# A change to a kernel

A Trainium2 kernel in Tile. Each change is traced through the code before it is run; then its result is given, and at the end why.

## The inputs

From the reference program:

~~~python
D_MODEL = 2048
BATCH = 1
SEQ = 512
DEPTH = 1
DEC_BATCH = 8
DEC_SEQ = 4
PAST_LEN = 2048
PAGE_SIZE = 128
N_META = 16
WINDOW = 128
BLOCK = 128
A_HEADS = 16
A_KV_HEADS = 4
A_GROUP = A_HEADS // A_KV_HEADS
A_HEAD_DIM = 64
A_ROT_DIM = A_HEAD_DIM // 4
A_ROPE_THETA = 500000.0
A_WIDTH = A_HEADS * A_HEAD_DIM
A_KV_WIDTH = A_KV_HEADS * A_HEAD_DIM
R_HEADS = 8
R_KEY_DIM = 128
R_VAL_DIM = 256
R_QK_WIDTH = R_HEADS * R_KEY_DIM
R_V_WIDTH = R_HEADS * R_VAL_DIM
R_ROPE_THETA = 10000.0
R_CHUNK = 128
EPS = 1e-6
GN_EPS = 1e-5
NEG_INF = -1e30
SPLITS = (A_WIDTH, A_KV_WIDTH, A_KV_WIDTH, A_WIDTH, R_QK_WIDTH, R_QK_WIDTH, R_V_WIDTH, R_V_WIDTH, D_MODEL, D_MODEL)
SPLIT_POINTS = tuple(int(s) for s in np.cumsum(SPLITS)[:-1])
IN_WIDTH = sum(SPLITS)
kernel_name = "hybrid_swa_sink_retention_meta_step"
_first_inputs = setup_inputs
_narrow_inputs = setup_inputs
~~~

The reference program's inputs, by name, type and shape:

~~~text
x_prompt: float32 [1, 512, 2048]
x_sample: float32 [8, 4, 2048]
cache_win_k: float32 [1, 8, 128, 4, 64]
cache_win_v: float32 [1, 8, 128, 4, 64]
state_ret: float32 [1, 8, 8, 128, 256]
meta_tokens: float32 [16, 2048]
norm_gain: float32 [1, 2048]
w_in: float32 [1, 2048, 12800]
q_norm_gain: float32 [1, 64]
k_norm_gain: float32 [1, 64]
attn_sinks: float32 [1, 16]
ret_gn_gain: float32 [1, 2048]
ret_gn_bias: float32 [1, 2048]
w_branch_attn: float32 [1, 1024, 2048]
w_branch_ret: float32 [1, 2048, 2048]
w_out: float32 [1, 2048, 2048]
~~~

## The kernel

This version passes the check below. Parts that the changes do not touch are left out, as marked.

~~~python
from contextlib import ExitStack
import numpy as np
import concourse.bass as bass
import concourse.tile as tile
from concourse import mybir
from concourse._compat import with_exitstack
F32 = mybir.dt.float32
F32R = mybir.dt.float32r
AF = mybir.ActivationFunctionType
ALU = mybir.AluOpType
AX = mybir.AxisListType
P = 128
D = 2048
NK = 16
SEQ = 512
NS = 32
NM = 16
TF = 560
TC = 544
NEG = -1e30
RH = 8
LG = np.log(1.0 - np.exp(np.linspace(np.log(1.0 / 32), np.log(1.0 / 512), RH))).astype(np.float32)
C_QA, C_KA, C_VA, C_ZA = 0, 1024, 1280, 1536
C_QR, C_KR, C_VR, C_ZR, C_GA, C_GR = 2560, 3584, 4608, 6656, 8704, 10752
def rope_angles(pos, rot, theta):
    half = rot // 2
    arg = np.float32(-np.log(theta) * 2.0) * np.arange(half, dtype=np.float32) / np.float32(rot)
    inv = np.exp(arg.astype(np.float64))
    ang = pos.astype(np.float32)[:, None] * inv.astype(np.float32)[None, :]
    a = ang.astype(np.float64)
    return np.cos(a).astype(np.float32), np.sin(a).astype(np.float32)
def shape_tables():
    f = np.float32
    t = {}
    t["c_ident"] = np.eye(P, dtype=f)
    pos = np.concatenate([16 + np.arange(SEQ), 2048 + np.tile(np.arange(4), 8), np.arange(NM)])
    pad = np.zeros(5 * P, np.int64)
    pad[:TF] = pos
    c, s = rope_angles(pad, 16, 500000.0)
    cc = np.concatenate([c, c], 1).reshape(5, P, 16).transpose(1, 0, 2)
    ss = np.concatenate([-s, s], 1).reshape(5, P, 16).transpose(1, 0, 2)
    t["c_arope"] = np.ascontiguousarray(np.stack([cc, ss], 1)).reshape(P, 160)
    c, s = rope_angles(pos, 128, 10000.0)
    t["c_rcos"] = np.ascontiguousarray(np.concatenate([c, c], 1).T)
    t["c_rsin"] = np.ascontiguousarray(np.concatenate([s, -s], 1).T)
    q = np.arange(P)[:, None]
    j = np.arange(P)[None, :]
    t["c_mask"] = np.concatenate(
        [np.where(j > q, 0, NEG), np.zeros((P, NM)), np.where(j <= q, 0, NEG), np.zeros((P, NM))],
        1).astype(f)
    sm = np.full((8, P, 176), NEG, f)
    for b in range(8):
        for g in range(4):
            for r in range(32):
                row = 32 * g + r
                tt = r % 4
                if r >= 16:
                    sm[b, row] = 0
                    continue
                sm[b, row, :128] = np.where(np.arange(128) > tt, 0, NEG)
                sm[b, row, 128 + 4 * b:128 + 4 * b + tt + 1] = 0
                sm[b, row, 160:176] = 0
    t["c_smask"] = sm
    sel = np.zeros((16, P), f)
    for g in range(4):
        for r in range(16):
            sel[4 * g + r // 4, 32 * g + r] = 1
    t["c_sel"] = sel
    lg = LG.astype(np.float64)
    ks = 128.0 ** -0.5
    rel = np.arange(P)[None, :] - np.arange(P)[:, None]
    dec = np.where(rel[None] >= 0, np.exp(np.maximum(rel, 0)[None] * lg[:, None, None]), 0.0) * ks
    qd = np.exp((np.arange(P)[None, :] + 1.0) * lg[:, None])
    t["c_dec"] = dec.astype(f)
    t["c_qdec"] = qd.astype(f)
    sd = np.zeros((RH, P, P), np.float64)
    for b in range(8):
        for t1 in range(4):
            for t2 in range(t1 + 1):
                col = 32 * (b % 4) + 4 * (b // 4) + t1
                for r in range(3):
                    sd[:, 32 * r + 4 * b + t2, col] = np.exp((t1 - t2) * lg) * ks
    t["c_sdec"] = sd.astype(f)
    wk = np.zeros((P, 2, RH), np.float64)
    wk[:, 0] = np.exp((127.0 - np.arange(P))[:, None] * lg[None]) * ks
    wk[:96, 1] = np.exp((3.0 - np.arange(96) % 4)[:, None] * lg[None]) * ks
    wk[96:112, 1] = np.exp((15.0 - np.arange(16))[:, None] * lg[None]) * ks
    mb = ((np.arange(P)[:, None] % 32) // 4 == np.arange(8)[None, :]) & (np.arange(P) < 96)[:, None]
    t["c_small"] = np.concatenate([wk.reshape(P, 16), mb], 1).astype(f)
    return t
TABLES = shape_tables()
@with_exitstack
def hybrid_step(ctx: ExitStack, tc: tile.TileContext, A, O):
    nc = tc.nc
    NSLOT = 45
    NLATE = 35
    NRAW = 6
    NSPL = 4
    W_AHEAD = 3
    NACT = 3
    LAG = 2
    D2, D3, D4, DQ = 3, 5, 4, 7
    ctx.enter_context(tc.manual_schedule())
    const = ctx.enter_context(tc.tile_pool(name="const", bufs=1))
    slotp = ctx.enter_context(tc.tile_pool(name="slotp", bufs=NSLOT))
    spl = ctx.enter_context(tc.tile_pool(name="spl", bufs=4))
    k4 = ctx.enter_context(tc.tile_pool(name="k4", bufs=6))
    sm = ctx.enter_context(tc.tile_pool(name="sm", bufs=3))
    dram = ctx.enter_context(tc.tile_pool(name="dram", bufs=1, space=bass.MemoryType.DRAM))
    st_setup, st_att, st_ret = ExitStack(), ExitStack(), ExitStack()
    pmain = ctx.enter_context(tc.tile_pool(name="pmain", bufs=2, space=bass.MemoryType.PSUM))
    psetup = st_setup.enter_context(tc.tile_pool(name="psetup", bufs=4, space=bass.MemoryType.PSUM))
    att = st_att.enter_context(tc.tile_pool(name="att", bufs=1))
    pools = {}
    def slot(dt=F32, name="slot"):
        return slotp.tile([P, TF], dt, tag="slot", name=name)
    def t4(dt=F32, name="t4"):
        return k4.tile([P, 1024], dt, tag="k4", name=name)
    def psb(name="psb"):
        return pools["side"].tile([P, 512], F32, tag="ps", name=name)
    def psmain(name="pm"):
        return pmain.tile([P, 2, 512], F32, tag="pm", name=name)
    def cst(shape, name, src=None, dt=F32):
        t = const.tile(shape, dt, name=name)
        if src is not None:
            nc.sync.dma_start(t, src)
        return t
    def tr(out, in_, n=P):
        nc.tensor.transpose(out, in_, ident[:n, :n])
    def split(hi, lo, src, eng=nc.vector):
        nc.scalar.activation(out=hi, in_=src, func=AF.Copy)
        eng.tensor_tensor(out=lo, in0=src, in1=hi.bitcast(F32), op=ALU.subtract)
    def r3(ap, n):
        return ap.rearrange("p (a n) -> p a n", n=n)
    a_scr = dram.tile([8, P, TC], F32, name="a_scr")
    m_scr = dram.tile([NK, P, TC], F32, name="m_scr")
    g_scr = dram.tile([NK, P, TC], F32, name="g_scr")
    r_scr = dram.tile([NK, P, TC], F32, name="r_scr")
    s_scr = dram.tile([NK, P, TC], F32, name="s_scr")
    nhalf = cst([P, 16], "nhalf")
    nc.gpsimd.memset(nhalf, -0.5)
    ss = cst([P, 5, 4], "xss")
    nc.gpsimd.memset(ss, 0.0)
    xparts = [[] for _ in range(5)]
    xp = A["x_prompt"][0].rearrange("(i p) d -> i p d", p=P)
    def load_x(i, cs=range(4)):
        for c in cs:
            t = slot(name="xin")
            nc.sync.dma_start(t[:, :512], xp[i][:, c * 512:c * 512 + 512])
            xparts[i].append(t[:, :512])
    ident = const.tile([P, P], F32, name="ident")
    gains_r = const.tile([48, P], F32, name="gains_r")
    def load_ext():
        xparts[4] = []
        for c in range(2):
            t = t4(name="xext")
            cs = slice(c * 1024, c * 1024 + 1024)
            nc.sync.dma_start(t[0:NS], A["x_sample"].rearrange("b t d -> (b t) d")[:, cs])
            nc.sync.dma_start(t[NS:48], A["meta_tokens"][:, cs])
            xparts[4] += [t[:48, :512], t[:48, 512:1024]]
    def rsqrt(out, in_, scale, eps, n):
        p = in_.shape[0]
        nc.vector.tensor_scalar(out=out, in0=in_, scalar1=scale, scalar2=eps, op0=ALU.mult, op1=ALU.add)
        nc.gpsimd.tensor_tensor(out=out, in0=out, in1=nhalf[:p, :n], op=ALU.pow)
    gains = cst([P, 48], "gains")
    xrs = cst([P, 5], "xrs")
    rrow = cst([P, TF], "rrow")
    ones = cst([P, P], "ones")
    nc.gpsimd.memset(ones, 1.0)
    def sq(i, c):
        n = P if i < 4 else 48
        junk = att.tile([P, 512], F32, name="xjunk", bufs=2)
        x = xparts[i][c]
        if c % 2 == 0:
            nc.scalar.activation(out=junk[:n, :512], in_=x, func=AF.Square, accum_out=ss[:n, i, c:c + 1])
        else:
            nc.vector.scalar_tensor_tensor(out=junk[:n, :512], in0=x, scalar=1.0, in1=x, op0=ALU.mult,
                                           op1=ALU.mult, accum_out=ss[:n, i, c:c + 1])
    def rstd_side():
        dg = slot(name="diag")
        nc.vector.tensor_tensor(out=r3(dg[:, :512], P), in0=ident.unsqueeze(1).to_broadcast([P, 4, P]),
                                in1=xrs[:, 0:4].unsqueeze(2).to_broadcast([P, 4, P]), op=ALU.mult)
        nc.vector.tensor_scalar(out=dg[:48, 512:], in0=ident[:48, :48], scalar1=xrs[:48, 4:5], scalar2=None, op0=ALU.mult)
        yield 4
        pr = psb("prow"), psb("prowx")
        nc.tensor.matmul(pr[0], ones, dg[:, :512])
        nc.tensor.matmul(pr[1][:, :48], ones[:48], dg[:48, 512:])
        nc.scalar.activation(out=rrow[:, :512], in_=pr[0], func=AF.Copy)
        nc.scalar.activation(out=rrow[:, 512:], in_=pr[1][:, :48], func=AF.Copy)
    XH, XL = [], []
    def make_x(k, half):
# ... lines 192 to 194 left out
        px = psetup.tile([P, 512], F32, tag="px", name="px")
        c0, c1 = (0, 256) if half == 0 else (256, TF)
        for i in ((0, 1) if half == 0 else (2, 3, 4)):
            n = P if i < 4 else 48
            o = i * P - c0
            tr(px[:, o:o + n], xparts[i][k // 4][:, (k % 4) * P:(k % 4) * P + P], n)
        h, l = XH[k][:, c0:c1], XL[k][:, c0:c1]
        g = gains[:, k:k + 1]
        nc.scalar.activation(out=h, in_=px[:, :c1 - c0], func=AF.Copy, scale=g)
        nc.vector.scalar_tensor_tensor(out=l, in0=px[:, :c1 - c0], scalar=g, in1=h.bitcast(F32),
                                       op0=ALU.mult, op1=ALU.subtract)
    def start(j0, j1):
        load_x(0)
        nc.sync.dma_start(ident, A["c_ident"])
        for i, nm in enumerate(("norm_gain", "ret_gn_gain", "ret_gn_bias")):
            nc.sync.dma_start(gains_r[16 * i:16 * i + 16], A[nm].rearrange("o (k p) -> (o k) p", p=P))
        load_x(1, range(0, 2))
        run_load(j0, 0)
        load_x(1, range(2, 4))
        run_load(j0, 1)
        load_x(2)
        load_ext()
        load_x(3)
        run_load(j1, 0)
        run_load(j1, 1)
        for t, src in late_loads:
            nc.sync.dma_start(t, src)
        for c in range(4):
            sq(0, c)
        pg = psetup.tile([P, 512], F32, tag="px", name="pg")
        tr(pg[:, :48], gains_r, 48)
        nc.vector.tensor_copy(gains, pg[:, :48])
        for k in range(3):
            make_x(k, 0)
        run_split(j0, 0)
        plan = ({1: "10 11", 4: "12 13", 12: "20", 13: "21", 14: "22", 15: "23"},
                {1: "40 41", 3: "42 43", 6: "30", 8: "31", 10: "32", 12: "33"})
        j0.cuts = ((0, 256), (256, TF))
        for k in range(NK):
            if k + 3 < NK:
                make_x(k + 3, 0)
            for o in plan[0].get(k, "").split():
                sq(int(o[0]), int(o[1]))
            if k >= LAG:
                run_mm(j0, k - LAG, (0,))
            if k in (1, 5, 8):
                run_split(j0, {1: 1, 5: 2, 8: 3}[k])
        for k in range(3):
            make_x(k, 1)
            if k < LAG:
                run_mm(j0, k + NK - LAG, (0,))
        for k in range(NK):
            run_mm(j0, k, (1,))
            if k + 3 < NK:
                make_x(k + 3, 1)
            for o in plan[1].get(k, "").split():
                sq(int(o[0]), int(o[1]))
            if k % 4 == 3:
                run_split(j1, k // 4, nc.gpsimd)
        nc.vector.tensor_reduce(out=xrs, in_=ss, axis=AX.X, op=ALU.add)
        rsqrt(xrs, xrs, 1.0 / D, 1e-6, 5)
        st_setup.close()
        pools["side"] = ctx.enter_context(tc.tile_pool(name="pside", bufs=4, space=bass.MemoryType.PSUM))
        side_add(rstd_side(), 12)
        j0.evac(None)
    late_loads = []
    def lcst(shape, name, src, pool=const):
        t = pool.tile(shape, F32, name=name)
        late_loads.append((t, src))
        return t
# ... lines 265 to 267 left out
    qkg = att.tile([P, 2, 1, 64], F32, name="qkg")
    late_loads.append((qkg[:, 0], A["q_norm_gain"].unsqueeze(0).to_broadcast([P, 1, 64])))
    late_loads.append((qkg[:, 1], A["k_norm_gain"].unsqueeze(0).to_broadcast([P, 1, 64])))
    sinkb = lcst([P, 16], "sinkb", A["attn_sinks"].to_broadcast([P, 16]))
    sinkr = att.tile([P, 1], F32, name="sinkr")
    sel = lcst([16, P], "sel", A["c_sel"], pool=att)
    sinkc = lcst([16, 1], "sinkc", A["attn_sinks"].rearrange("o h -> h o"), pool=att)
    class Job:
        def __init__(self, w, c0, nk, rhs, n, evac, pre=None, need=None, kdone=None):
            self.w, self.c0, self.nk, self.rhs, self.n, self.evac = w, c0, nk, rhs, n, evac
            self.pre, self.need, self.kdone, self.cuts = pre, need, kdone, None
            self.ps, self.raw = None, None
            self.nsteps = nk // 4
    class Pair:
        STEPS = ((1, 0, True), (6, 1, True), (5, 2, True), (7, 1, False), (2, 0, False), (4, 1, False), (3, 2, False))
        nsteps = 7
        count = [0]
        def __init__(self, w, c0, nk, rhs, n, evac, pre=None, need=None):
            self.w, self.c0, self.nk, self.rhs, self.n, self.evac = w, c0, nk, rhs, n, evac
            self.pre, self.need = pre, need
            self.raw, self.wsp = {}, {}
            self.y = None
    pair_banks = []
    def pair_load(job, q):
        f, k = ((0, 0), (1, 0), (1, 1), (0, 1))[q]
        kh = job.nk // 2
        t = t4(name="wraw")
        wv = job.w[k * kh * P:(k + 1) * kh * P, job.c0 + f * P:job.c0 + f * P + P].rearrange("(k p) c -> p k c", p=P)
        nc.sync.dma_start(r3(t[:, :kh * P], P), wv)
        job.raw[q] = t[:, :kh * P]
    def wsum(out, a, b):
        nc.vector.tensor_tensor(out=out, in0=a, in1=b, op=ALU.add)
    def pair_sum(job, s):
        n = job.nk // 2 * P
        r = job.raw
        if s == 0:
            r["x"] = t4(name="wsum")[:, :n]
            wsum(r["x"], r[0], r[1])
        elif s == 1:
            wsum(r[0], r["x"], r[2])
        elif s == 2:
            wsum(r[1], r[1], r[2])
        elif s == 3:
            wsum(r[0], r[0], r[3])
    def pair_split(job, s):
        n = job.nk // 2 * P
        r = job.raw
        if s == 0:
            pair_sum(job, 0)
        src = r[0] if s < 2 else r.pop({2: 1, 3: "x", 4: 3, 5: 2, 6: 0}[s])
        hi, lo = (spl.tile([P, 1024], F32R, tag="spl", name="wspl")[:, :n] for _ in range(2))
        split(hi, lo, src)
        job.wsp[s] = r3(hi, P), r3(lo, P)
        pair_sum(job, s + 1)
    def pair_step(job, s):
        if s == 0:
            if not pair_banks:
                for i in range(2):
                    t = psmain(name=f"pp{i}")
                    pair_banks.extend(t[:, q] for q in range(2))
            c = 3 * Pair.count[0]
            Pair.count[0] += 1
            job.ps = [pair_banks[(c + i) % 4][:, :job.n] for i in range(3)]
            job.y = job.pre()
        n = job.n
        form, bank, fresh = Pair.STEPS[s]
        wh, wl = job.wsp.pop(s)
        kh = job.nk // 2
        seq = [(wh, k, q) for k in range(kh) for q in range(2)] + [(wl, k, 0) for k in range(kh)]
        for i, (w, k, q) in enumerate(seq):
            nc.tensor.matmul(job.ps[bank], w[:, k], job.rhs(form, k)[q], start=fresh and i == 0,
                             stop=i == len(seq) - 1, skip_group_check=True)
            if i % 6 == 5:
                clock[0] += 1
                side_step()
        a, b, d = job.ps
        (y0a, y0b), (y1a, y1b) = ((y[:, :n], y[:, n:2 * n]) for y in job.y)
        if s == 0:
            nc.scalar.activation(out=y1a, in_=a, func=AF.Copy)
        elif s == 1:
            nc.vector.tensor_tensor(out=y0b, in0=b, in1=y1a, op=ALU.add)
        elif s == 3:
            nc.vector.tensor_tensor(out=y1b, in0=b, in1=y1a, op=ALU.add)
            nc.vector.scalar_tensor_tensor(out=y1b, in0=d, scalar=-1.0, in1=y1b, op0=ALU.mult, op1=ALU.subtract)
        elif s == 4:
            nc.scalar.activation(out=y0a, in_=a, func=AF.Copy)
        elif s == 5:
            nc.vector.scalar_tensor_tensor(out=y1a, in0=b, scalar=-1.0, in1=y1a, op0=ALU.mult, op1=ALU.subtract)
        elif s == 6:
            nc.vector.tensor_tensor(out=y0b, in0=d, in1=y0b, op=ALU.add)
        if s in job.evac:
            job.evac[s]()
    def run_load(job, hf):
        if isinstance(job, Pair):
            return pair_load(job, hf)
        if hf == 0:
            job.raw, job.wsp = job.raw or {}, {}
            if job.pre:
                job.pre()
        raw = t4(name="wraw")
        nk, n = (2, 512) if job in outs else (8, P)
        wv = job.w[hf * nk * P:(hf + 1) * nk * P, job.c0:job.c0 + n].rearrange("(k p) c -> p k c", p=P)
        nc.sync.dma_start(r3(raw, n), wv)
        job.raw[hf] = raw
    def run_split(job, s, eng=nc.vector):
        if isinstance(job, Pair):
            return pair_split(job, s)
        if job in outs:
            src = r3(job.raw[s // 2], 512)[:, s % 2]
            if s % 2:
                hi, lo = (late(F32R, "wspl")[:, :512] for _ in range(2))
            else:
                wt = spl.tile([P, 2, 512], F32R, tag="spl", name="wspl")
                hi, lo = wt[:, 0], wt[:, 1]
        else:
            src = r3(job.raw[s // 2], P)[:, 4 * (s % 2):4 * (s % 2) + 4]
            wt = spl.tile([P, 2, 4, P], F32R, tag="spl", name="wspl")
            hi, lo = wt[:, 0], wt[:, 1]
        split(hi, lo, src, eng)
        job.wsp[s] = hi, lo
        if s % 2 == 1 and job not in outs:
            job.raw.pop(s // 2)
    def run_mm(job, k, hs=(0, 1)):
        if k == 0 and not job.ps:
            job.ps = psmain("pproj")
        ps = job.ps
        cuts = job.cuts or ((0, job.n), (job.n, 2 * job.n))
        wh, wl = (w[:, k % 4] for w in job.wsp[k // 4])
        xh, xl = job.rhs(k)
        st, en = k == 0, k == job.nk - 1
        for w, x, a, e in ((wh, xh, st, False), (wh, xl, False, False), (wl, xh, False, en)):
            for h in hs:
                c0, c1 = cuts[h]
                nc.tensor.matmul(ps[:, h, :c1 - c0], w, x[:, c0:c1], start=a, stop=e)
    outs = []
    waiting, active = [], []
    clock = [0]
    def side_add(gen, delay=2):
        waiting.append([gen, clock[0] + delay])
    def side_step(nact=NACT, force=False):
        while waiting and len(active) < nact:
            active.append(waiting.pop(0))
        best = None
        for e in list(active):
            if e[1] <= clock[0] or force:
                if best is None or e[1] < best[1]:
                    best = e
                if not force:
                    break
        if best is None:
            return bool(active)
        try:
            d = next(best[0])
            best[1] = clock[0] + (d or 2)
        except StopIteration:
            active.remove(best)
        return True
    def side_drain(cond=lambda: False):
        while not cond() and (active or waiting):
            side_step(force=True)
    def run_jobs(jobs):
        steps = [(j, s) for j in jobs + outs for s in range(j.nsteps)]
        loads = [(j, h) for j in jobs + outs for h in range(4 if isinstance(j, Pair) else j.nsteps // 2)]
        start(jobs[0], jobs[1])
        loaded, done_ = 4, 8
        def held(job, s):
            return 2 if isinstance(job, Pair) else (s + 1) % 2 if job in outs else 1
        def load_more():
            nonlocal loaded
            while loaded < len(loads):
                job = loads[loaded][0]
                live = sum(len(j.raw) for j in seen if j.raw)
                if isinstance(job, Pair) or job in outs:
                    spare = any(isinstance(j, Pair) and j.raw and not j.begun for j in seen + [job])
                    if live + spare >= NRAW:
                        return
                elif live >= 3:
                    return
                if job not in seen:
                    job.begun = False
                    job.raw = {}
                    seen.append(job)
                run_load(*loads[loaded])
                loaded += 1
        seen = [jobs[0], jobs[1]]
        for i, (j, s) in enumerate(steps):
            if i < 4:
                continue
            while done_ <= min(i + W_AHEAD, len(steps) - 1):
                if sum(held(*steps[q]) for q in range(i, done_ + 1)) > NSPL:
                    break
                load_more()
                run_split(*steps[done_])
                steps[done_][0].begun = True
                done_ += 1
                load_more()
            seen[:] = [q for q in seen if q.raw or not getattr(q, "begun", True)]
            if isinstance(j, Pair):
                if s == 0 and j.need:
                    side_drain(j.need)
                pair_step(j, s)
                continue
            if j in outs:
                out_step(j, s)
                continue
            if s == 0 and j.need:
                side_drain(j.need)
            for k in range(4 * s, 4 * s + 4):
                run_mm(j, k)
                if j.kdone:
                    j.kdone(k)
                if k == j.nk - 1:
                    j.evac(r3ps(j))
                clock[0] += 1
                side_step()
    def r3ps(job):
        return job.ps[:, :, :job.n]
    def xr(k):
        return XH[k], XL[k]
    def evac_copy(ps, dst, n):
        nc.scalar.activation(out=r3(dst[:, :2 * n], n), in_=ps, func=AF.Copy)
    def evac_norm(ps, dst, n):
        nc.vector.tensor_tensor(out=r3(dst[:, :2 * n], n), in0=ps, in1=r3(rrow[:, :2 * n], n), op=ALU.mult)
    KH, KL = [None] * 4, [None] * 4
    done = {}
    rt = {}
    kxT = att.tile([P, 2, 48], F32, name="kxT")
    V4 = att.tile([P, 1024], F32, name="v4a")
    V4v = r3(V4, 256)
    vx = att.tile([48, 256], F32, name="vx")
    vz = att.tile([P, 4, 2, 64], F32, name="vz")
    nc.gpsimd.memset(vz, 0.0)
    vms = att.tile([P, 4, P], F32R, name="vms")
    qz = att.tile([P, 1024], F32, name="qz")
    qzv = qz.rearrange("p (b g c) -> p b g c", b=8, g=4)
    nc.gpsimd.memset(qz, 0.0)
    szs = att.tile([P, 8, 32], F32, name="szs")
    def to_tokens(raw, next_):
        kt = att.tile([P, 5, P], F32, tag="kt", name="kt", bufs=2)
        pa, pb = psb("pta"), psb("ptb")
        for i in range(4):
            tr(pa[:, i * P:i * P + P], raw[:, i * P:i * P + P])
        w = next_
        tr(pb[:w, :P], raw[:, SEQ:SEQ + w])
        nc.gpsimd.memset(kt[:, 4], 1.0)
        nc.vector.tensor_tensor(out=kt[:, 0:4], in0=r3(pa, P), in1=xrs[:, 0:4].unsqueeze(2).to_broadcast([P, 4, P]),
                                op=ALU.mult)
        nc.vector.tensor_scalar(out=kt[:w, 4], in0=pb[:w, :P], scalar1=xrs[:w, 4:5], scalar2=None, op0=ALU.mult)
        return kt
    def norm_rope(kt, which):
        kv = kt.rearrange("p a (h d) -> p (a h) d", d=64)
        k4d = kt.rearrange("p a (h d) -> p a h d", d=64)
        sq = att.tile([P, 10, 64], F32, tag="sq", name="sq", bufs=1)
        nc.scalar.activation(out=sq, in_=kv, func=AF.Square)
        rs = sm.tile([P, 10, 1], F32, name="rs")
        rs2 = rs.rearrange("p a o -> p (a o)")
        nc.vector.tensor_reduce(out=rs2, in_=sq, axis=AX.X, op=ALU.add)
        rsqrt(rs2, rs2, 1.0 / 64, 1e-6, 10)
        yield 6
        nc.vector.tensor_tensor(out=kv, in0=kv, in1=rs.to_broadcast([P, 10, 64]), op=ALU.mult)
        nc.vector.tensor_tensor(out=kv, in0=kv, in1=qkg[:, which].to_broadcast([P, 10, 64]), op=ALU.mult)
        t1 = att.tile([P, 5, 2, 16], F32, name="rt1")
        t2 = att.tile([P, 5, 2, 16], F32, name="rt2")
        cc = arope[:, 0].to_broadcast([P, 5, 2, 16])
        nc.vector.tensor_tensor(out=t1, in0=k4d[:, :, :, 0:16], in1=cc, op=ALU.mult)
        for a, b in ((0, 8), (8, 0)):
            s = arope[:, 1, :, :, a:a + 8].to_broadcast([P, 5, 2, 8])
            nc.vector.tensor_tensor(out=t2[:, :, :, a:a + 8], in0=k4d[:, :, :, b:b + 8], in1=s, op=ALU.mult)
        nc.vector.tensor_tensor(out=k4d[:, :, :, 0:16], in0=t1, in1=t2, op=ALU.add)
    def k_side(n, raw):
        kt = to_tokens(raw, 48)
        yield 3
        yield from norm_rope(kt, 1)
# ... lines 541 to 550 left out
        for j in range(2):
            kh, kl = (att.tile([P, TF], F32R, tag="kk", name=q, bufs=8) for q in ("kh", "kl"))
            src = slice(64 * j, 64 * j + 64)
            for d in (slice(0, 64), slice(64, 128)):
                for c, w in ((0, 288), (288, 272)):
                    nc.scalar.activation(out=kh[d, c:c + w], in_=pk[c // 288][src, :w], func=AF.Copy)
            for d in (slice(0, 64), slice(64, 128)):
                for c, w in ((0, 288), (288, 272)):
                    nc.vector.tensor_tensor(out=kl[d, c:c + w], in0=pk[c // 288][src, :w],
                                            in1=kh[d, c:c + w].bitcast(F32), op=ALU.subtract)
            KH[2 * n + j], KL[2 * n + j] = kh, kl
            yield 3
        nc.sync.dma_start(O["win_k_prompt"][0, 0, :, 2 * n:2 * n + 2, :], kt[:, 3].rearrange("p (h d) -> p h d", d=64))
        for b in range(8):
            nc.sync.dma_start(O["win_k_sample"][0, b, 124:128, 2 * n:2 * n + 2, :],
                         kt[4 * b:4 * b + 4, 4].rearrange("p (h d) -> p h d", d=64))
    def v_side(n, raw):
        pa, pb = psb("pva"), psb("pvb")
        for i in range(4):
            tr(pa[:, i * P:i * P + P], raw[:, i * P:i * P + P])
        tr(pb[:48, :P], raw[:, SEQ:TF])
        yield
        cs = slice(n * P, n * P + P)
        nc.vector.tensor_tensor(out=V4v[:, :, cs], in0=r3(pa, P),
                                in1=xrs[:, 0:4].unsqueeze(2).to_broadcast([P, 4, P]), op=ALU.mult)
        nc.vector.tensor_scalar(out=vx[:, cs], in0=pb[:48, :P], scalar1=xrs[:48, 4:5], scalar2=None, op0=ALU.mult)
# ... lines 577 to 588 left out
    def pair_side(i, raw, get_sz):
        g = i // 2
        kt = to_tokens(raw, 32)
        yield 2
        yield from norm_rope(kt, 0)
# ... lines 594 to 598 left out
        Q = []
# ... lines 600 to 609 left out
        yield 4
        while KH[g] is None or not done.get("v"):
            yield 1
        st = {"n": 0, "ms": slot(F32R, "ms")}
        for blk in range(4):
            side_add(block_side(i, blk, Q, st, get_sz))
    def block_side(i, blk, Q, st, get_sz):
        g = i // 2
        nkeys = 272 if blk else 144
        c0 = 144 * (blk - 1) if blk else 0
        m0 = 0 if blk else 144
        ko, mo = (144, P) if blk else (0, P)
        tt = slot(name="ptile")
        pt3 = r3(tt[:, :2 * nkeys], nkeys)
        mx = sm.tile([P, 2], F32, name="mx")
        sums = sm.tile([P, 2], F32, name="sums")
# ... lines 626 to 634 left out
        nmx = sm.tile([P, 2], F32, name="nmx")
        es = sm.tile([P, 2], F32, name="es")
# ... lines 637 to 648 left out
        pc = sm.tile([P, 4, 2, NM], F32, tag="s512", name="pc", bufs=9)
# ... lines 650 to 656 left out
        PT = slot(name="PT")
# ... lines 658 to 690 left out
    def sample_load(b2):
        t, m = att.tile([P, 1024], F32, name="kvc", bufs=2), slot(name="smk")
        tv = t.rearrange("p (s b d) -> p s b d", s=2, b=2)
        for q, nm in enumerate(("k", "v")):
            nc.sync.dma_start(tv[:, q], A["cache_win_" + nm][0, 2 * b2:2 * b2 + 2].rearrange("b p h d -> p b (h d)"))
        mv = r3(m[:, :352], 176)
        nc.sync.dma_start(mv, A["c_smask"][2 * b2:2 * b2 + 2].rearrange("b p n -> p b n"))
        return tv[:, 0], tv[:, 1], mv
    smp = []
    def sample_side():
# ... lines 701 to 706 left out
        for b in range(8):
# ... lines 708 to 724 left out
            mx = sm.tile([P, 1], F32, name="smx")
            sums = sm.tile([P, 1], F32, name="ssum")
            nmx = sm.tile([P, 1], F32, name="snmx")
            es = sm.tile([P, 1], F32, name="ses")
# ... lines 729 to 741 left out
            PT = slot(name="sPT")
# ... lines 743 to 761 left out
        oas = att.tile([P, 8, 8, 4], F32, tag="oas", name="oas", bufs=1)
# ... lines 763 to 778 left out
        pools["ret"] = st_ret.enter_context(tc.tile_pool(name="ret", bufs=1))
        for i in range(2):
            rt["qp", i] = pools["ret"].tile([P, 4, 32], F32, name=f"qpad{i}")
            rt["qd", i] = pools["ret"].tile([P, 2, 4, 32], F32, name=f"qpd{i}")
            nc.gpsimd.memset(rt["qp", i], 0.0)
            nc.gpsimd.memset(rt["qd", i], 0.0)
        for i in range(3):
            rt["rep", i] = pools["ret"].tile([P, P], F32, name=f"rep{i}")
            nc.gpsimd.memset(rt["rep", i], 0.0)
        done["ret"] = True
    def copy_windows():
        for nm in ("k", "v"):
            nc.sync.dma_start(O[f"win_{nm}_sample"][0, :, 0:124], A[f"cache_win_{nm}"][0, :, 4:128])
    w_in = A["w_in"][0]
    def job_raw(c0, n, after):
        def ev(ps):
            t = slot(name="raw")
            if job.cuts:
                for h, (a, b) in enumerate(job.cuts):
                    nc.scalar.activation(out=t[:, a:b], in_=job.ps[:, h, :b - a], func=AF.Copy)
            else:
                evac_copy(ps, t, n)
            side_add(after(t), 3)
        job = Job(w_in, c0, NK, xr, n, ev)
        return job
    szt = {}
    def job_silu(c0, store):
        def ev(ps):
            t = slot(name="sz")
            evac_norm(ps, t, 272)
            nc.scalar.activation(out=t[:, :TC], in_=t[:, :TC], func=AF.Silu)
            store(t)
        return Job(w_in, c0, NK, xr, 272, ev)
    def job_gate(c0, scr, alloc=slot):
        def ev(ps):
            t = alloc(name="sg")
            evac_norm(ps, t, 272)
            nc.scalar.activation(out=t[:, :TC], in_=t[:, :TC], func=AF.Sigmoid)
            nc.sync.dma_start(scr, t[:, :TC])
        return Job(w_in, c0, NK, xr, 272, ev)
    jobs = []
# ... lines 820 to 823 left out
    def mark(fn):
        jobs[-1].evac = (lambda e: (lambda ps: (e(ps), fn())))(jobs[-1].evac)
# ... lines 826 to 832 left out
    def load_rope():
        rt["c"], rt["s"] = slot(name="rcos"), slot(name="rsin")
        nc.sync.dma_start(rt["c"][:, :TF], A["c_rcos"])
        nc.sync.dma_start(rt["s"][:, :TF], A["c_rsin"])
        for q in "cs":
            nc.gpsimd.tensor_tensor(out=rt[q][:, :TF], in0=rt[q][:, :TF], in1=rrow, op=ALU.mult)
    mark(load_rope)
    def job_rope(c0, n, store):
        def ev(ps):
            o, t = slot(name="rot"), slot(name="rtmp")
            c, s = r3(rt["c"][:, :2 * n], n), r3(rt["s"][:, :2 * n], n)
            ov, tv = r3(o[:, :2 * n], n), r3(t[:, :2 * n], n)
            nc.vector.tensor_tensor(out=ov, in0=ps, in1=c, op=ALU.mult)
            nc.vector.tensor_tensor(out=tv[0:64], in0=ps[64:128], in1=s[64:128], op=ALU.mult)
            nc.vector.tensor_tensor(out=tv[64:128], in0=ps[0:64], in1=s[0:64], op=ALU.mult)
            nc.gpsimd.tensor_tensor(out=o[:, :2 * n], in0=o[:, :2 * n], in1=t[:, :2 * n], op=ALU.add)
            store(o)
        return Job(w_in, c0, NK, xr, n, ev)
    def ret_side(h, R):
# ... lines 852 to 856 left out
        def r512(dt=F32, name="r512"):
            return rp_.tile([P, P], dt, tag="r512", name=name, bufs=7)
        def r1k(dt=F32, name="r1k"):
            return rp_.tile([P, 256], dt, tag="r1k", name=name, bufs=15)
        def r2k(dt=F32, name="r2k"):
            return rp_.tile([P, 512], dt, tag="r2k", name=name, bufs=7)
# ... lines 863 to 900 left out
        qd = r2k(name="qd")
        nc.gpsimd.tensor_tensor(out=r3(qd, P), in0=r3(qT[:, :512], P),
                                in1=qdc.unsqueeze(1).to_broadcast([P, 4, P]), op=ALU.mult)
        qs = qT[:, 512:TC].rearrange("p (a b t) -> p a b t", a=2, t=4)
        for a in range(2):
            nc.gpsimd.tensor_copy(qp[:, :, 4 * a:4 * a + 4], qs[:, a])
            nc.gpsimd.tensor_tensor(out=qpd[:, a, :, 4 * a:4 * a + 4], in0=qs[:, a],
                                    in1=qdc[:, 0:4].unsqueeze(1).to_broadcast([P, 4, 4]), op=ALU.mult)
        yield 3
        innh, innl, qdh, qdl = (r2k(F32R, q) for q in ("innh", "innl", "qdh", "qdl"))
        nc.scalar.activation(out=innh, in_=inn, func=AF.Copy)
        nc.gpsimd.tensor_tensor(out=innl, in0=inn, in1=innh.bitcast(F32), op=ALU.subtract)
        nc.scalar.activation(out=qdh, in_=qd, func=AF.Copy)
        nc.gpsimd.tensor_tensor(out=qdl, in0=qd, in1=qdh.bitcast(F32), op=ALU.subtract)
        kwm = rp_.tile([P, 1024], F32R, name="kwm")
        kwv = r3(kwm, P)
        nc.gpsimd.tensor_tensor(out=kwv, in0=kst.bitcast(F32).unsqueeze(1).to_broadcast([P, 8, P]),
                                in1=small[:, 16:24].unsqueeze(2).to_broadcast([P, 8, P]), op=ALU.mult)
        Vh, Vl = t4(F32R, "rvh"), rp_.tile([P, 1024], F32R, name="rvl", bufs=1)
        Vhv, Vlv = r3(Vh, 256), r3(Vl, 256)
        for n in range(2):
            pa = psb("rva")
            for c in range(4):
                tr(pa[:, c * P:c * P + P], R["v"][n][:, c * P:c * P + P])
            cs = slice(n * P, n * P + P)
            nc.scalar.activation(out=Vhv[:, :, cs], in_=r3(pa, P), func=AF.Copy)
            nc.vector.tensor_tensor(out=Vlv[:, :, cs], in0=r3(pa, P), in1=Vhv[:, :, cs].bitcast(F32), op=ALU.subtract)
            yield 3
        pb = psb("rvb")
# ... lines 930 to 945 left out
        def split_state(c):
            Sh[c], Sl[c] = r1k(F32R, "Sh"), r1k(F32R, "Sl")
            split(Sh[c], Sl[c], S[c])
# ... lines 949 to 954 left out
        for c2 in range(2):
            pu = psb("ru")
            for c in (2 * c2, 2 * c2 + 1):
                cs = slice(c * P, c * P + P)
                o = pu[:, (c % 2) * 256:(c % 2) * 256 + 256]
                nc.tensor.matmul(o, kwh[:, cs], Vhv[:, c], start=True, stop=False)
                nc.tensor.matmul(o, kwh[:, cs], Vlv[:, c], start=False, stop=False)
                nc.tensor.matmul(o, kwl[:, cs], Vhv[:, c], start=False, stop=True)
            for c in (2 * c2, 2 * c2 + 1):
                S[c + 1] = r1k(name="S")
                nc.vector.scalar_tensor_tensor(out=S[c + 1], in0=S[c], scalar=g128,
                                               in1=pu[:, (c % 2) * 256:(c % 2) * 256 + 256],
                                               op0=ALU.mult, op1=ALU.add)
            for c in (2 * c2 + 1, 2 * c2 + 2):
                if c < 4:
# ... lines 970 to 972 left out
        pos = psb("rso")
        nc.tensor.matmul(pos[:, :256], itr, vst, start=True, stop=False, skip_group_check=True)
        for b in range(8):
            r = 32 * (b % 4)
            nc.tensor.matmul(pos[r:r + 8, :256], qpd[:, b // 4, b % 4, 0:8], Sts[b // 4][:, b % 4], start=False,
                             stop=b >= 4, skip_group_check=True)
        yield 3
        for b2 in range(4):
# ... lines 981 to 983 left out
            sv = Sts[b2 // 2][:, 2 * (b2 % 2):2 * (b2 % 2) + 2]
            nc.vector.scalar_tensor_tensor(out=sv, in0=sv, scalar=g4, in1=r3(pu, 256), op0=ALU.mult, op1=ALU.add)
            yield 2
            if b2 % 2 == 1:
                bs = slice(4 * (b2 // 2), 4 * (b2 // 2) + 4)
                nc.sync.dma_start(O["ret_sample"][0, bs, h].rearrange("b p e -> p b e"), Sts[b2 // 2])
        on = rp_.tile([P, 1024], F32, name="on")
        onv = r3(on, 256)
        ons = r1k(name="ons")
        def gnorm(srcs, dsts):
            k = len(srcs)
            st = sm.tile([P, 2, 6], F32, name="gst")
            mv = sm.tile([P, 2, 2], F32, name="gmv")
            rs = sm.tile([P, 2], F32, name="grs")
# ... lines 998 to 1016 left out
        for n in range(2):
# ... lines 1018 to 1026 left out
            nc.vector.tensor_scalar(out=rp[:, 512:TC].rearrange("p (a b t) -> p a b t", a=2, t=4), in0=ptv[:, 0:2],
                                    scalar1=gg, scalar2=gb, op0=ALU.mult, op1=ALU.add)
            nc.gpsimd.tensor_tensor(out=rp[:, :TC], in0=rp[:, :TC], in1=sz[n][:, :TC], op=ALU.mult)
            nc.sync.dma_start(r_scr[kt_], rp[:, :TC])
            yield
        done["r", h] = True
        if h == RH - 1:
            yield 1
            st_ret.close()
            pools["late"] = ctx.enter_context(tc.tile_pool(name="late", bufs=NLATE))
            done["late"] = True
    for h in range(RH):
        R = {"v": {}, "z": {}}
        jobs.append(job_rope(C_KR + h * P, 280, lambda t, R=R: R.__setitem__("k", t)))
        jobs.append(job_rope(C_QR + h * P, 272, lambda t, R=R: R.__setitem__("q", t)))
        for n in range(2):
            jobs.append(job_silu(C_ZR + (2 * h + n) * P, lambda t, R=R, n=n: R["z"].__setitem__(n, t)))
        for n in range(2):
            def ev(ps, R=R, n=n, h=h):
                t = slot(name="rvraw")
                evac_norm(ps, t, 280)
                R["v"][n] = t
                if n == 1:
                    side_add(ret_side(h, R))
            jobs.append(Job(w_in, C_VR + (2 * h + n) * P, NK, xr, 280, ev))
    RHI, RLO, AH, AL = [], [], [], []
    def late(dt=F32, name="late"):
        return pools["late"].tile([P, TC], dt, tag="late", name=name)
    def load_split(scr, n, hs, ls, cond, alloc=slot):
        while not cond():
            yield
        ahead = []
        for k in range(n + 2):
            if k < n:
                t = slot(name="ld")
                nc.sync.dma_start(t[:, :TC], scr[k])
                ahead.append(t)
                yield
            if k >= 2:
                t = ahead[k - 2]
                h, l = alloc(F32R, "fh"), alloc(F32R, "fl")
                split(h[:, :TC], l[:, :TC], t[:, :TC])
                hs.append(h)
                ls.append(l)
                yield
    for n in range(8, NK):
        jobs.append(job_gate(C_GA + n * P, s_scr[n]))
    mark(lambda: side_add(load_split(a_scr, 8, AH, AL, lambda: done.get("late"), late)))
    for n in range(NK):
        jobs.append(job_gate(C_GR + n * P, g_scr[n]))
    mark(lambda: side_add(load_forms(r_scr, 8, RF)))
    free_slots = [NSLOT - 7]
    def ftile(dt, name):
        if free_slots[0]:
            free_slots[0] -= 1
            return slot(dt, name)
        return late(dt, name)
    RF = []
    def load_forms(scr, nkh, forms):
        h = 272
        for k in range(nkh):
            t1, t2 = slot(name="ld"), slot(name="ld")
            nc.sync.dma_start(t1[:, :TC], scr[k])
            nc.sync.dma_start(t2[:, :TC], scr[k + nkh])
            yield 2 if k else 8
            u, t = t4(name="fu"), t4(name="ft")
            b11, b12, b21, b22 = t1[:, :h], t1[:, h:TC], t2[:, :h], t2[:, h:TC]
            nc.vector.tensor_tensor(out=u[:, :h], in0=b11, in1=b12, op=ALU.subtract)
            nc.vector.scalar_tensor_tensor(out=u[:, h:TC], in0=u[:, :h], scalar=-1.0, in1=b22, op0=ALU.mult,
                                           op1=ALU.subtract)
            nc.vector.tensor_tensor(out=t[:, :h], in0=b22, in1=b12, op=ALU.subtract)
            nc.vector.scalar_tensor_tensor(out=t[:, h:TC], in0=u[:, h:TC], scalar=-1.0, in1=b21, op0=ALU.mult,
                                           op1=ALU.subtract)
            yield 2
            f = {}
            one = ftile(F32R, "f1")
            split(one[:, :h], one[:, h:TC], b11)
            f[1] = one[:, :h], one[:, h:TC]
            for src, (p, q) in ((t2, (2, 3)), (u, (5, 6)), (t, (7, 4))):
                hi, lo = ftile(F32R, "fh"), ftile(F32R, "fl")
                split(hi[:, :TC], lo[:, :TC], src[:, :TC])
                f[p] = hi[:, :h], lo[:, :h]
                f[q] = hi[:, h:TC], lo[:, h:TC]
                yield 2
            forms.append(f)
    def job_ya(n):
        t = {}
        def pre():
            t[0] = slot(name="sga")
            nc.sync.dma_start(t[0][:, :TC], s_scr[n])
        def ev(ps):
            tv = r3(t[0][:, :TC], 272)
            nc.vector.tensor_tensor(out=tv, in0=ps, in1=tv, op=ALU.mult)
            nc.sync.dma_start(m_scr[n], t[0][:, :TC])
        return Job(A["w_branch_attn"][0], n * P, 8, lambda k: (AH[k], AL[k]), 272, ev, pre=pre,
                   need=lambda: len(AH) == 8)
    for n in range(NK):
        jobs.append(job_ya(n))
    M32 = []
    MH, ML, MS = [], [], []
    def mtile(name):
        return slot(F32R, name)
    def split_m(k):
        h, l = mtile("mh"), mtile("ml")
        split(h[:, :512], l[:, :512], M32[k][:, :512])
        if not MS:
            MS.append(slot(name="ms"))
        nc.gpsimd.tensor_copy(MS[0][:, 32 * k:32 * k + 32], M32[k][:, 512:TC])
        MH.append(h)
        ML.append(l)
    def job_yr(q):
        t = {}
        def pre():
            t["y"] = [late(name="y") for _ in range(2)]
            return t["y"]
        def fetch():
            t["s"], t["m"] = [slot(name="sgl") for _ in range(2)], [late(name="m1l") for _ in range(2)]
            for i in range(2):
                nc.sync.dma_start(t["s"][i][:, :TC], g_scr[2 * q + i])
                nc.sync.dma_start(t["m"][i][:, :TC], m_scr[2 * q + i])
        def finish(i):
            y, m = t["y"][i][:, :TC], t["m"][i][:, :TC]
            nc.vector.tensor_tensor(out=y, in0=y, in1=t["s"][i][:, :TC], op=ALU.mult)
            nc.vector.tensor_tensor(out=m, in0=m, in1=y, op=ALU.add)
            M32.append(t["m"][i])
        def first():
            finish(1)
            if q == NK // 2 - 1:
                for k in range(8, NK - 2):
                    split_m(k)
        def last():
            finish(0)
            M32[-2:] = M32[:-3:-1]
            if q == NK // 2 - 1:
                split_m(NK - 2)
                split_m(NK - 1)
        def some():
            if q == NK // 2 - 1:
                for k in range(8):
                    split_m(k)
        return Pair(A["w_branch_ret"][0], 2 * q * P, NK, lambda p, k: RF[k][p], 272,
                    {2: fetch, 4: some, 5: first, 6: last}, pre=pre, need=lambda: len(RF) == 8)
    for q in range(NK // 2):
        jobs.append(job_yr(q))
    banks = []
    xsm = A["x_sample"].rearrange("b t d -> (b t) d")
    ysm = O["y_sample"].rearrange("b t d -> (b t) d")
    def out_mm(j, blk, k):
        wh, wl = j.wsp[k]
        h, l = (m[k][:, blk * P:blk * P + P] for m in (MH, ML))
        for i, (x, w) in enumerate(((h, wh), (h, wl), (l, wh))):
            nc.tensor.matmul(j.banks[blk], x, w, start=k == 0 and i == 0, stop=k == NK - 1 and i == 2)
    def out_sample(j, k0):
        for g in range(4):
            k = k0 + g
            nc.tensor.matmul(j.banks[4][32 * g:32 * g + 32], MS[0][:, 32 * k:32 * k + 32],
                             r3(j.raw[k // 2], 512)[:, k % 2], start=k0 == 0, stop=k0 == NK - 4, skip_group_check=True)
            if g % 2:
                j.raw.pop(k // 2)
    def out_load(j):
        cs = slice(j.c0, j.c0 + 512)
        for blk in range(4):
            t = late(name="xres")
            nc.sync.dma_start(t[:, :512], A["x_prompt"][0, blk * P:blk * P + P, cs])
            j.x.append(t[:, :512])
        t = late(name="xs")
        nc.sync.dma_start(t[:NS, :512], xsm[:, cs])
        j.x.append(t[:NS, :512])
    def out_evac(j, blk):
        cs = slice(j.c0, j.c0 + 512)
        o, x = j.banks[blk], j.x[blk]
        if blk < 4:
            n = 2 if j is outs[-1] and blk == 3 else 1
            for i in range(n):
                c = slice(i * 512 // n, (i + 1) * 512 // n)
                nc.vector.tensor_tensor(out=x[:, c], in0=o[:, c], in1=x[:, c], op=ALU.add)
                nc.sync.dma_start(O["y_prompt"][0, blk * P:blk * P + P, cs][:, c], x[:, c])
        else:
            for i in range(4):
                nc.vector.tensor_tensor(out=x, in0=o[32 * i:32 * i + 32], in1=x, op=ALU.add)
            nc.sync.dma_start(ysm[:, cs], x)
    def out_step(j, s):
        if not banks:
            side_drain()
            banks.extend(psb(f"pout{i}") for i in range(4))
# ... lines 1212 to 1214 left out
        if s == 0:
            j.x, j.banks = [], [banks[i] for i in ((0, 1, 2, 3, 4), (6, 7, 0, 1, 5), (2, 3, 6, 7, 4),
                                                   (0, 1, 2, 3, 5))[outs.index(j)]]
        if s == 6:
            out_load(j)
        last = j is outs[-1]
        if not last or s < NK - 4:
            for blk in range(4):
                out_mm(j, blk, s)
        if s % 4 == 3:
            out_sample(j, s - 3)
        if s == NK - 1:
            for blk in (4, 0, 1, 2, 3) if last else range(5):
                if last and blk < 4:
                    for k in range(NK - 4, NK):
                        out_mm(j, blk, k)
                out_evac(j, blk)
    for c in range(4):
        j = Job(A["w_out"][0], c * 512, NK, None, 0, None)
        j.nsteps = NK
        outs.append(j)
    run_jobs(jobs)
    side_drain()
_INS = ["x_prompt", "x_sample", "cache_win_k", "cache_win_v", "state_ret", "meta_tokens", "norm_gain", "w_in",
        "q_norm_gain", "k_norm_gain", "attn_sinks", "ret_gn_gain", "ret_gn_bias", "w_branch_attn",
        "w_branch_ret", "w_out"]
_OUTS = [("y_prompt", (1, 512, 2048)), ("y_sample", (8, 4, 2048)), ("win_k_prompt", (1, 1, 128, 4, 64)),
         ("win_v_prompt", (1, 1, 128, 4, 64)), ("ret_prompt", (1, 1, 8, 128, 256)),
         ("win_k_sample", (1, 8, 128, 4, 64)), ("win_v_sample", (1, 8, 128, 4, 64)),
         ("ret_sample", (1, 8, 8, 128, 256))]
def kernel(**inputs):
    import concourse.bacc as bacc
    from concourse.bass_utils import run_bass_kernel_spmd
    nc = bacc.Bacc("TRN2", target_bir_lowering=False, num_devices=1, dynamic_dma_scratch_size=1024)
    arrays, ins, outs = {}, {}, {}
    for name in _INS:
        arrays[name] = np.ascontiguousarray(inputs[name])
    arrays.update(TABLES)
    for name, a in arrays.items():
        ins[name] = nc.dram_tensor(name, a.shape, mybir.dt.from_np(a.dtype), kind="ExternalInput").ap()
    for name, shape in _OUTS:
        outs[name] = nc.dram_tensor("o_" + name, shape, F32, kind="ExternalOutput").ap()
    with tile.TileContext(nc) as tc:
        hybrid_step(tc, ins, outs)
    r = run_bass_kernel_spmd(nc, [arrays], core_ids=[0])
    return tuple(r.results[0]["o_" + name] for name, _ in _OUTS)
~~~

## The check

Each version is built for the chip and then run in the instruction-level simulator with its race detector on. The run must end, and the outputs must be finite and agree with the reference within bounds. A version can fail by a data race, a semaphore race, a deadlock, NaN or inf, wrong values, a read of memory that it has not written, or a refusal by the build. The simulator fills memory that was never written with NaN and refuses most reads of bytes that still belong to an earlier tile. Tile gives a tile its slot at its first write; tiles of one tag take their slots in the order in which the code first writes them, while other ready work may be reordered; a deadlock over slots is found when the kernel is built.

## Change 1, to the kernel above

~~~diff
--- before.py
+++ after.py
@@ -89,11 +89,12 @@
     t["c_small"] = np.concatenate([wk.reshape(P, 16), mb], 1).astype(f)
     return t
 TABLES = shape_tables()
+SCRATCH = 4096
 @with_exitstack
 def hybrid_step(ctx: ExitStack, tc: tile.TileContext, A, O):
     nc = tc.nc
     NSLOT = 45
-    NLATE = 35
+    NLATE = 33
     NRAW = 6
     NSPL = 4
     W_AHEAD = 3
@@ -289,31 +290,29 @@
             self.y = None
     pair_banks = []
     def pair_load(job, q):
-        f, k = ((0, 0), (1, 0), (1, 1), (0, 1))[q]
         kh = job.nk // 2
+        def block(f, k):
+            return job.w[k * kh * P:(k + 1) * kh * P, job.c0 + f * P:job.c0 + f * P + P].rearrange(
+                "(k p) c -> p k c", p=P)
         t = t4(name="wraw")
-        wv = job.w[k * kh * P:(k + 1) * kh * P, job.c0 + f * P:job.c0 + f * P + P].rearrange("(k p) c -> p k c", p=P)
-        nc.sync.dma_start(r3(t[:, :kh * P], P), wv)
-        job.raw[q] = t[:, :kh * P]
+        first, more = (((0, 0), None), ((0, 0), (1, 0)), ((1, 0), (1, 1)), ((1, 1), None), ((0, 1), None))[q]
+        tv = r3(t[:, :kh * P], P)
+        nc.sync.dma_start(tv, block(*first))
+        if more:
+            nc.gpsimd.dma_start(tv, block(*more), accum_op=ALU.add)
+        job.raw[(0, "x", 1, 2, 3)[q]] = t[:, :kh * P]
     def wsum(out, a, b):
         nc.vector.tensor_tensor(out=out, in0=a, in1=b, op=ALU.add)
     def pair_sum(job, s):
         n = job.nk // 2 * P
         r = job.raw
-        if s == 0:
-            r["x"] = t4(name="wsum")[:, :n]
-            wsum(r["x"], r[0], r[1])
-        elif s == 1:
+        if s == 1:
             wsum(r[0], r["x"], r[2])
-        elif s == 2:
-            wsum(r[1], r[1], r[2])
         elif s == 3:
             wsum(r[0], r[0], r[3])
     def pair_split(job, s):
         n = job.nk // 2 * P
         r = job.raw
-        if s == 0:
-            pair_sum(job, 0)
         src = r[0] if s < 2 else r.pop({2: 1, 3: "x", 4: 3, 5: 2, 6: 0}[s])
         hi, lo = (spl.tile([P, 1024], F32R, tag="spl", name="wspl")[:, :n] for _ in range(2))
         split(hi, lo, src)
@@ -427,7 +426,7 @@
             side_step(force=True)
     def run_jobs(jobs):
         steps = [(j, s) for j in jobs + outs for s in range(j.nsteps)]
-        loads = [(j, h) for j in jobs + outs for h in range(4 if isinstance(j, Pair) else j.nsteps // 2)]
+        loads = [(j, h) for j in jobs + outs for h in range(5 if isinstance(j, Pair) else j.nsteps // 2)]
         start(jobs[0], jobs[1])
         loaded, done_ = 4, 8
         def held(job, s):
@@ -438,8 +437,7 @@
                 job = loads[loaded][0]
                 live = sum(len(j.raw) for j in seen if j.raw)
                 if isinstance(job, Pair) or job in outs:
-                    spare = any(isinstance(j, Pair) and j.raw and not j.begun for j in seen + [job])
-                    if live + spare >= NRAW:
+                    if live >= NRAW:
                         return
                 elif live >= 3:
                     return
@@ -1075,7 +1073,7 @@
     for n in range(NK):
         jobs.append(job_gate(C_GR + n * P, g_scr[n]))
     mark(lambda: side_add(load_forms(r_scr, 8, RF)))
-    free_slots = [NSLOT - 7]
+    free_slots = [NSLOT - 6]
     def ftile(dt, name):
         if free_slots[0]:
             free_slots[0] -= 1
@@ -1245,7 +1243,7 @@
 def kernel(**inputs):
     import concourse.bacc as bacc
     from concourse.bass_utils import run_bass_kernel_spmd
-    nc = bacc.Bacc("TRN2", target_bir_lowering=False, num_devices=1, dynamic_dma_scratch_size=1024)
+    nc = bacc.Bacc("TRN2", target_bir_lowering=False, num_devices=1, dynamic_dma_scratch_size=SCRATCH)
     arrays, ins, outs = {}, {}, {}
     for name in _INS:
         arrays[name] = np.ascontiguousarray(inputs[name])
~~~

### Trace

1. The diff in order.
   - `SCRATCH = 4096`, used later as the builder's DMA scratch size in place of 1024.
   - `NLATE` 35 to 33: two fewer `late` slots of 544 * 4 = 2176 bytes, 4352 bytes in all.
   - `pair_load` now takes q = 0..4. It writes `raw[0]`, `raw["x"]`, `raw[1]`, `raw[2]`, `raw[3]` (tag `k4`); q = 1 and 2 add a second block by a gpsimd accumulating DMA.
   - `pair_sum` and `pair_split` lose the vector sums for s = 0 and s = 2.
   - `run_jobs`: five loads per Pair, and the `spare` term goes.
   - `free_slots` goes from `NSLOT - 7` = 38 to `NSLOT - 6` = 39.

2. Values of the Pair weights. The old blocks were r0 = (0,0), r1 = (1,0), r2 = (1,1), r3 = (0,1), with x = r0 + r1 and later r1 + r2. Now `raw["x"]` is (0,0) + (1,0), and `raw[1]` is (1,0) + (1,1). The old split 2 used r1 after the sum for s = 2, so the operand is equal. The sums for s = 1 and s = 3 stay. The algebra is unchanged.

3. Is the accumulate legal and ordered? The Trainium skill's DMA page ties accumulation during a DMA to gpsimd, and warns that an accumulate beside another access of the same bytes needs the earlier completion semaphore. Both DMAs write the same tile `t` through `tv`, so Tile records a write after write and puts in that wait. Source and destination are both F32, each element is named once, and the destination is SBUF. The later `split` reads the same tile, so it waits too. This closes.

4. Are the loads there when the splits read them? Split 0 is followed by `wsum(r[0], r["x"], r[2])`, so q = 0..3 must be in. In a steady trip the old job has 4 raws after split 2, so the next job gets 2. After splits 3, 4, 5 and 6 the pairs are 3+3, 2+4, 1+5 and 0+5, plus one for the job after. At split 0 all five are present. Live never exceeds `NRAW` = 6, which equals `k4` `bufs=6`; no `wsum` tile is added any more. This closes.

5. The `k4` tiles `fu` and `ft` against the first Pair loads. Let T0 be the clock at which the last gate job's `mark` adds `load_forms`. It first runs at T0+2; `yield 2 if k else 8` puts the k=0 `u` at T0+10, and k=1 loads at T0+18. Each later k takes 10 clocks, so k loads at T0+8+10k: k=7 at T0+78, `u` at T0+80, last split at T0+86. Pair loads need the last ya raw in: ya 15 loads when raw 12 is popped, at ya step 22, clock T0+89. The Pair tiles come after the last `fu` and `ft`, so this closes.

6. The `late` pool. `load_forms` makes 7 tiles per k, 56 in all. With 39 from `slot`, 17 come from `late`. During ya the 16 AH/AL tiles are live: 16 + 17 = 33, exactly `NLATE`. At Pair 7, `pre` needs 17 + 14 m tiles + 2 y = 33, with pair 6's y released by earlier vector work. At its `fetch`, forms 1, 6 and 5 are done, which frees 7. This fits with nothing over.

7. The `slot` pool must pay for that one tile. What else is live there during ya? `job_ya` writes `sga` in `pre`, which `run_load` calls, and its last reader is `nc.sync.dma_start(m_scr[n], t[0][:, :TC])` in `ev`. `load_forms` holds `t1`, `t2`, both named `ld`. X tiles and rope tables have their last reads in earlier jobs.

8. Counting `sga`. At ya step i = 2a the split of step 2a+3 pops raw a+1; live raws fall from 3 to 2, and `elif live >= 3` lets job a+4 load. Job a's `ev` runs at the end of step 2a+1. So `sga` of a, a+1, a+2, a+3, a+4 are live: five through steps 2a and 2a+1, until ya 15 has loaded.

9. Counting forms. k = 0..4 take 35 slots. k = 5 takes `one`, `fh`, `fl` at T0+62 and one more `fh` at T0+64: 39. The rest go to `late`. At those points `ld` is down to t1/t2 and then none: the peak is 38 forms + `t2` + 5 `sga` = 44, so k = 5 fits.

10. k = 6 loads at T0+68. That is after 67 ya k-trips, inside step 16, so a = 8 and `sga` 8..12 are live. Slots: 39 + 5 = 44, `t1` takes the 45th, and `t2` needs a 46th. With the old 38 the same point is 38 + 5 + 2 = 45, exactly `NSLOT`, so the old constant 7 is five `sga` plus two `ld`.

11. Can a slot come free for `t2`? The 39 form tiles are read by Pair jobs, which require `len(RF) == 8`, and so k = 6 and 7 first. `t1` of k = 6 is read by the form code that also reads `t2`. The nearest `sga`, number 8, is freed by its `m_scr` store, written after step 17 on the sync queue. The `t2` load is earlier on that same queue, and `tc.manual_schedule()` is in force, taken here as keeping written order. The load waits for a release behind itself: a cycle.

12. Might reordering save it? Only if the builder moves the `m_scr` store past the blocked load. The exact fits of 45 and 33 point to written order.

13. Space: scratch grows by 3072 bytes and `late` shrinks by 4352. While `att` or `ret` is open the total cannot be formed from the printed lines. The omitted parts of the attention and `out_step` code do not touch this count.

14. Ranking: the accumulating loads and the Pair weights hold. The `slot` pool is one short at the k = 6 `t2` load, on every run in written order. The forecast is a slot deadlock, found at the build.

Verdict before the run: it deadlocks (chance of passing: 17 in 100).

### Result

The version deadlocked.

~~~text
DeadlockException: Deadlock detected!
Tile ld_16936 (needed by I-16938, InstDMACopy from kernel.py::1088) is waiting for a slot of tag 'slot' of pool 'slotp' (bufs=45); all of that tag's slots are held by f1_16368, f1_16469, f1_16567, f1_16675, f1_16773, f1_16874, fh_16371, fh_16390, fh_16406, fh_16472, fh_16488, fh_16514, fh_16570, fh_16596, fh_16612, fh_16678, fh_16694, fh_16713, fh_16776, fh_16795, fh_16811, fh_16877, fh_16893, fl_16372, fl_16391, fl_16407, fl_16473, fl_16489, fl_16515, fl_16571, fl_16597, fl_16613, fl_16679, fl_16695, fl_16714, fl_16777, fl_16796, fl_16812, fl_16878, ld_16935, sga_16585, sga_16664, sga_16744,  [cut]
Tile pproj_17073 (needed by I-17074, InstMatmult from kernel.py::400) is waiting for a slot of tag 'pm' of pool 'pmain' (bufs=2); all of that tag's slots are held by pproj_16912, pproj_16994.
If the tiles on a line above must be live at the same time, raise bufs= for their tag or give some of them another tag.
  line 1255, in kernel: with tile.TileContext(nc) as tc:
~~~

## Trying a fix

Steps 8 to 11 found it. The first line names 6 `f1`, 17 `fh` and 16 `fl`, which are the 39 forms, plus `ld_16935` and three `sga` before the cut; 45 leaves five for `sga`. `ld_16936` is `t2` of k = 6. The `pproj` line follows from that stall.

~~~diff
--- before.py
+++ after.py
@@ -1110,13 +1110,14 @@
     def job_ya(n):
         t = {}
-        def pre():
-            t[0] = slot(name="sga")
-            nc.sync.dma_start(t[0][:, :TC], s_scr[n])
+        def fetch(k):
+            if k == 0:
+                t[0] = slot(name="sga")
+                nc.sync.dma_start(t[0][:, :TC], s_scr[n])
         def ev(ps):
             tv = r3(t[0][:, :TC], 272)
             nc.vector.tensor_tensor(out=tv, in0=ps, in1=tv, op=ALU.mult)
             nc.sync.dma_start(m_scr[n], t[0][:, :TC])
-        return Job(A["w_branch_attn"][0], n * P, 8, lambda k: (AH[k], AL[k]), 272, ev, pre=pre,
-                   need=lambda: len(AH) == 8)
+        return Job(A["w_branch_attn"][0], n * P, 8, lambda k: (AH[k], AL[k]), 272, ev,
+                   need=lambda: len(AH) == 8, kdone=fetch)
     for n in range(NK):
         jobs.append(job_ya(n))
~~~

`kdone` loads `sga` after a job's own k = 0, once the previous job's `m_scr` store is written. At most two `sga` are then live: 39 + 2 `ld` + 2 = 43 of 45. `late` stays at 33 and the space total does not move, which restoring `NSLOT - 7` would not allow. In Pair 7 the largest slot counts are 41 and 42. The risk left is a hidden fault in the scratch size or the accumulating loads. Chance of passing: 80 in 100.

The patched version passed the check.

The patched version passed in the simulator and was not run on a chip. The run bears out that all 39 forms fit in `slot` with 33 `late` slots, and lets the accumulating loads and `SCRATCH` stand. It does not measure the 43 of 45. This is a cure: it gives up only the `sga` load four jobs ahead.

## Why change 1 failed

The rule, from the code and the build's slot accounting: the tiles of one tag that must be live together may not exceed its `bufs`, counted with what loads ahead have already taken. A holder helps only if it can be freed before the waiting write. Before the change the count at this load was 38 + 5 + 2 = 45, an exact fit, and that alone protected these lines.

On a chip. The build stops while the instructions are being ordered, so no program exists and nothing reaches a chip.

The trace in hindsight. Steps 8 to 11 decided it, and they recount. Step 11 found the wait on the later `m_scr` store. The same evacuation also stands behind the `u` arithmetic on the vector queue, which the trace did not mention and which likely explains the `pproj` line.

Step 12 rested on a guess about `tc.manual_schedule()`; the result settles that no reordering rescued the load.

The first build stopped before the accumulating loads of steps 2 to 4 could run. The patched version keeps them and passed, as it does with the 33 `late` slots of step 6 and with the scratch size whose space total step 13 left open. No second fault showed.

To carry over. When a change adds long-lived tiles to a tag, here by a budget such as `free_slots`, recount that tag at its busiest write, including tiles that prefetching allocates several jobs ahead. Where the count exceeds `bufs`, check that a holder can be freed before the waiting write.
